# A change to a kernel

A Trainium2 kernel in raw Bass. Each change is traced through the code before it is run; then its result is given, and at the end why.

## The inputs

From the reference program:

~~~python
D_MODEL = 1024
BATCH = 1
SEQ = 512
DEPTH = 2
N_MIXERS = 2
HEAD_DIM = 64
N_HEADS = D_MODEL // HEAD_DIM
FOX_HEADS = N_HEADS
DSA_Q_HEADS = N_HEADS
DSA_KV_HEADS = 4
GROUP = DSA_Q_HEADS // DSA_KV_HEADS
IDX_HEADS = 8
IDX_DIM = 64
TOPK_MAX = 256
Q_BLOCK = 128
D_FF = 2816
CONV_WIDTH = 3
EPS = 1e-6
FORGET_BIAS = 3.0
N_FOX_LAYERS = (DEPTH + 1) // 2
N_DSA_LAYERS = DEPTH // 2
FOX_IN = 3 * FOX_HEADS * HEAD_DIM + FOX_HEADS
DSA_QW = DSA_Q_HEADS * HEAD_DIM
DSA_KVW = DSA_KV_HEADS * HEAD_DIM
DSA_SPLITS = [DSA_QW, DSA_QW + DSA_KVW, DSA_QW + 2 * DSA_KVW,
              DSA_QW + 2 * DSA_KVW + IDX_HEADS * IDX_DIM,
              DSA_QW + 2 * DSA_KVW + IDX_HEADS * IDX_DIM + IDX_DIM]
DSA_IN = DSA_SPLITS[-1] + IDX_HEADS
kernel_name = 'hybrid_fox_dsa_convffn'
_drawn_inputs = setup_inputs
def setup_inputs(seed: int = 0) -> dict:
    key = jax.random.key(seed)
    ks = jax.random.split(key, 24)
    f32 = jnp.float32
    def dense(k, shape, fan_in, mult=1.0):
        return jax.random.normal(k, shape, f32) * (mult * fan_in ** -0.5)
    def gain(k, shape):
        return 1.0 + 0.02 * jax.random.normal(k, shape, f32)
    return {
        'x': jax.random.normal(ks[0], (BATCH, SEQ, D_MODEL), f32),
        'c': jax.random.normal(ks[1], (BATCH, D_MODEL), f32),
        'w_ada': dense(ks[2], (DEPTH, D_MODEL, 6 * D_MODEL), D_MODEL, 0.5),
        'b_ada': 0.01 * jax.random.normal(ks[3], (DEPTH, 6 * D_MODEL), f32),
        'g_norm_mix': gain(ks[4], (DEPTH, D_MODEL)),
        'g_norm_ffn': gain(ks[5], (DEPTH, D_MODEL)),
        'fox_w_in': dense(ks[6], (N_FOX_LAYERS, D_MODEL, FOX_IN), D_MODEL),
        'fox_b_f': FORGET_BIAS + 0.1 * jax.random.normal(ks[7], (N_FOX_LAYERS, FOX_HEADS), f32),
        'fox_g_q': gain(ks[8], (N_FOX_LAYERS, HEAD_DIM)),
        'fox_g_k': gain(ks[9], (N_FOX_LAYERS, HEAD_DIM)),
        'fox_w_out': dense(ks[10], (N_FOX_LAYERS, FOX_HEADS * HEAD_DIM, D_MODEL), FOX_HEADS * HEAD_DIM),
        'dsa_w_in': dense(ks[11], (N_DSA_LAYERS, D_MODEL, DSA_IN), D_MODEL),
        'dsa_g_q': gain(ks[12], (N_DSA_LAYERS, HEAD_DIM)),
        'dsa_g_k': gain(ks[13], (N_DSA_LAYERS, HEAD_DIM)),
        'dsa_g_kidx': gain(ks[14], (N_DSA_LAYERS, IDX_DIM)),
        'dsa_w_out': dense(ks[15], (N_DSA_LAYERS, DSA_QW, D_MODEL), DSA_QW),
        'ffn_w_up': dense(ks[16], (DEPTH, D_MODEL, 2 * D_FF), D_MODEL),
        'ffn_conv_w': dense(ks[17], (DEPTH, CONV_WIDTH, D_FF), CONV_WIDTH),
        'ffn_conv_b': 0.01 * jax.random.normal(ks[18], (DEPTH, D_FF), f32),
        'ffn_w_down': dense(ks[19], (DEPTH, D_FF, D_MODEL), D_FF),
    }
def setup_inputs(seed=0):
    import zlib
    import numpy as np
    out = dict(_drawn_inputs(seed))
    spreads = {}
    factors = {'g_norm_ffn': 3.821,
     'fox_b_f': 28.328,
     'fox_g_q': 7.79,
     'fox_g_k': 6.145,
     'dsa_g_q': 33.493,
     'dsa_g_k': 31.774,
     'dsa_g_kidx': 10.534,
     'ffn_conv_b': 5.371}
    for name, (base, spread) in spreads.items():
        noise = np.random.default_rng([zlib.crc32(name.encode()), seed]).standard_normal(out[name].shape)
        drawn = base * np.exp(spread * noise) if base else spread * noise
        out[name] = __import__('jax').numpy.asarray(drawn.astype(out[name].dtype))
    for name, factor in factors.items():
        out[name] = (out[name] * factor).astype(out[name].dtype)
    return out
~~~

## The kernel

This version passes the check below. Parts that the changes do not touch are left out, as marked.

~~~python
from contextlib import ExitStack
import concourse.bass as bass
from concourse import mybir
F32 = mybir.dt.float32
F32R = mybir.dt.float32r
ALU = mybir.AluOpType
ACT = mybir.ActivationFunctionType
AX_X = mybir.AxisListType.X
ds = bass.ds
P = 128
D = 1024
L = 512
FT = D // P
TT = L // P
HD = 64
NH = D // HD
NKV = 4
IH = 8
TOPK = L // 4
FF = 2816
UT = FF // P
EPS = 1e-6
MASKED = -3.0e38
TAKEN = -3.4028235e38
C_ID, C_CAUSAL, C_BLOCK, C_EVEN, C_ODD, C_HEAD, C_ONE, C_EPS, C_N = 0, 128, 256, 258, 259, 260, 276, 277, 278
FOX_IN, FOX_OUT, FOX_UP, FOX_DOWN = 0, 12, 16, 38
DSA_IDX, DSA_K, DSA_Q, DSA_V, DSA_OUT, DSA_UP, DSA_DOWN = 49, 51, 52, 56, 57, 61, 83
LOADS = 94
UNIT = 1024
V_CONVW, V_CONVB, V_GMIX, V_GFFN, V_ROWS = 0, 66, 88, 96, 104
V_BADA, V_C = 0, 96
G_FOXQ, G_FOXK, G_DSAQ, G_DSAK, G_KIDX, G_BF, G_ROWS = 0, 1, 2, 3, 4, 5, 6
GAIN = [0, 16]
def two_layers(nc, x, c, w_ada, b_ada, g_norm_mix, g_norm_ffn, fox_w_in, fox_b_f, fox_g_q, fox_g_k,
# ... lines 35 to 37 left out
    with ctx:
        def sem(name):
            return ctx.enter_context(nc.semaphore(name))
        def sems(name, n):
            return [sem(f"{name}{i}") for i in range(n)]
        def sb(name, shape, dt=F32, stack=ctx):
            return stack.enter_context(nc.sbuf_tensor(name, shape, dt))
# ... lines 45 to 50 left out
        ada_raw = sb("ada_raw", [P, 2, D])
        ada_acc = sb("ada_acc", [P, D])
        nt = sb("nt", [P, 4, L])
        rbs = sb("rbs", [P, L])
        cst = sb("cst", [P, C_N])
# ... lines 56 to 73 left out
        with ExitStack() as att:
            qk = sb("qk", [P, 16, L], stack=att)
            probsT = sb("probsT", [P, 4, L], stack=att)
            oP = sb("oP", [P, 2, TT, P], stack=att)
            biasq = sb("biasq", [P, L], F32R, stack=att)
            biask = sb("biask", [P, L], stack=att)
            biaskh = sb("biaskh", [P, 2, L], F32R, stack=att)
            cum = sb("cum", [P, L], stack=att)
            cumh = sb("cumh", [P, L], F32R, stack=att)
            with ExitStack() as proj:
# ... lines 84 to 92 left out
                sml1 = sb("sml1", [P, FT, HD + IH], F32R, stack=proj)
                wT = sb("wT", [P, L], stack=proj)
            with ExitStack() as heads:
                qSh = sb("qSh", [P, 2, L], F32R, stack=heads)
                qSl = sb("qSl", [P, 2, L], F32R, stack=heads)
                kSh = sb("kSh", [P, 2, L], F32R, stack=heads)
                kSl = sb("kSl", [P, 2, L], F32R, stack=heads)
            sb("below_values", [P, 5 * 1024], stack=att)
            with ExitStack() as fox:
                v0 = sb("v0", [P, TT, D], stack=fox)
# ... lines 103 to 119 left out
        bank = [ctx.enter_context(nc.psum_tensor(f"bank{i}", [P, 512], F32)) for i in range(8)]
        ST, RB, MISC, ADA = bank[4], bank[5], bank[6], bank[7]
        cst_in, c_in, vec_in, x_in, alibi_in, out_done = (sem(n) for n in ("cst_in", "c_in", "vec_in", "x_in", "alibi_in", "out_done"))
        raw_in = sems("raw_in", 2)
        w_hi = sem("w_hi")
        w_split = sem("w_split")
        unit_used = sem("unit_used")
        ada_in = sems("ada_in", 4)
        ada_used = sem("ada_used")
# ... lines 129 to 139 left out
        t_ready, hf_ready, h_ready = sem("t_ready"), sem("hf_ready"), sem("h_ready")
# ... lines 141 to 150 left out
        normed = sems("normed", 2)
# ... lines 152 to 154 left out
        bias_ready = sems("bias_ready", 2)
        wT_ready, w_ready, w_taken = sem("wT_ready"), sem("w_ready"), sem("w_taken")
        is_ready, relu_done, weighed, tk, mask_ready = (sem(n) for n in ("is_ready", "relu_done", "weighed", "tk", "mask_ready"))
        qk_high, qs_ready, kb_ready = sem("qk_high"), sem("qs_ready"), sem("kb_ready")
        s_ready, max_done, p_ready = sem("s_ready"), sem("max_done"), sem("p_ready")
        pt_ready, ptd_done, pta_done = sem("pt_ready"), sem("ptd_done"), sem("pta_done")
        pv_done, rec_done, o_done = sem("pv_done"), sem("rec_done"), sem("o_done")
# ... lines 162 to 166 left out
        oT_ready, oT_done = sem("oT_ready"), sem("oT_done")
        waits_passed = sem("waits_passed")
        block = ctx.enter_context(nc.Block())
        def wait_alone(eng, semaphore, count):
            eng.wait_ge(semaphore, count)
            eng.sem_inc(waits_passed, 1)
        def half(tensor, h):
            return tensor[64 * (h % 2):64 * (h % 2) + 64]
        def pair_tiles(l, g, p):
            return qk[:, ds(2 * g + p, 1), :], qk[:, ds(8 + (2 * g + p if l == 0 else g), 1), :]
        def turned_bank(s):
            return bank[4 + (s + (s >= 4) + (s >= 12)) % 2]
        def pair_bank(p):
            return bank[5 - p]
        @block.sync
        def _(sp):
            def load(n, slot, src, first=False):
                if not first:
                    sp.wait_ge(w_split, 2 * n - 2)
                dst = raw[:, slot, :]
                sp.dma_start(dst.rearrange("p (k c) -> p k c", k=src.shape[1]), src).then_inc(raw_in[slot], 16)
            def load_cols(n, slot, w, col, first=False):
                load(n, slot, w.rearrange("(k p) c -> p k c", p=P)[:, :, ds(col, 256)], first)
            def load_rows(n, slot, w, k):
                load(n, slot, w.rearrange("(k p) c -> p k c", p=P)[:, ds(k, 2), :])
            def ada_slices(layer, q, part, ks=range(FT)):
                for k in ks:
                    sp.wait_ge(ada_used, 8 * q + k - 1)
                    sp.dma_start(ada_raw[:, k % 2, :], w_ada[layer, k * P:(k + 1) * P, ds(part * D, D)]).then_inc(ada_in[k % 2], 16)
            def ada_start(q):
                for k in range(FT):
                    if 8 * q + k >= 4:
                        sp.wait_ge(ada_used, 8 * q + k - 3)
                    sp.dma_start(v0[:, k % 4, :], w_ada[0, k * P:(k + 1) * P, q * D:(q + 1) * D]).then_inc(ada_in[k % 4], 16)
            sp.dma_start(cst[:], consts).then_inc(cst_in, 16)
            sp.dma_start(vrows[V_BADA:V_C, 2, :], b_ada.rearrange("l (m p) -> (l m) p", p=P)).then_inc(c_in, 16)
            sp.dma_start(vrows[V_C:V_ROWS, 2, :], c.rearrange("a (m p) -> (a m) p", p=P)).then_inc(c_in, 16)
            for t in range(TT):
                sp.dma_start(xtok[:, t, :], x[0, t * P:(t + 1) * P, :]).then_inc(x_in, 16)
            ada_start(0)
            load_cols(0, 0, fox_w_in[0], 0, first=True)
            for l in range(2):
                sp.dma_start(vrows[V_CONVW:V_CONVB, l, :], ffn_conv_w[l].rearrange("w (m p) -> (w m) p", p=P)).then_inc(vec_in, 16)
                sp.dma_start(vrows[V_CONVB:V_GMIX, l, :], ffn_conv_b[l].rearrange("(m p) -> m p", p=P)).then_inc(vec_in, 16)
                sp.dma_start(vrows[V_GMIX:V_GFFN, l, :], g_norm_mix[l].rearrange("(m p) -> m p", p=P)).then_inc(vec_in, 16)
                sp.dma_start(vrows[V_GFFN:V_ROWS, l, :], g_norm_ffn[l].rearrange("(m p) -> m p", p=P)).then_inc(vec_in, 16)
            for row, g, n in ((G_FOXQ, fox_g_q, 2), (G_FOXK, fox_g_k, 2), (G_DSAQ, dsa_g_q, 2), (G_DSAK, dsa_g_k, 2),
                              (G_KIDX, dsa_g_kidx, 2), (G_BF, fox_b_f, 8)):
                sp.dma_start(vrows[row:row + 1, 3, :].rearrange("a (e d) -> a e d", e=n),
                             g.unsqueeze(1).to_broadcast([1, n, P // n])).then_inc(vec_in, 16)
            sp.dma_start(smr0[:], fox_w_in[0].rearrange("(k p) c -> p k c", p=P)[:, :, 3 * D:3 * D + NH]).then_inc(sm_in[0], 16)
            ada_start(1)
            load_cols(1, 1, fox_w_in[0], 256, first=True)
            for s in range(2):
                load_cols(2 + s, s, fox_w_in[0], 512 + 256 * s)
            with sp.Fori(1, 4) as i:
                for s in range(2):
                    load_cols(2 * i + 2 + s, s, fox_w_in[0], 512 * i + 512 + 256 * s)
                    ada_slices(0, 1 + i, 1 + i, range(4 * s, 4 * s + 4))
            for i in range(2):
                for s in range(2):
                    if i == 0:
# ... lines 229 to 234 left out
            def mlp_loads(l, up, down):
                def columns(i, between=lambda e: None):
                    load_cols(up + 2 * i, up % 2, ffn_w_up[l], 256 * i)
                    between(0)
                    load_cols(up + 2 * i + 1, (up + 1) % 2, ffn_w_up[l], FF + 256 * i)
                    between(2)
                if l == 0:
                    columns(0)
                    with sp.Fori(0, 5) as j:
                        for e in range(2):
                            columns(2 * j + e + 1, lambda k: ada_slices(1, 7 + j, 1 + j, range(4 * e + k, 4 * e + k + 2)))
                else:
# ... lines 247 to 253 left out
            for j in range(2):
                load_cols(DSA_IDX + j, (DSA_IDX + j) % 2, dsa_w_in[0], 1536 + 256 * j)
            sp.wait_ge(x_done[2], FT)
            sp.dma_start(smr1[:], dsa_w_in[0].rearrange("(k p) c -> p k c", p=P)[:, :, 2048:2120]).then_inc(sm_in[1], 16)
            sp.dma_start(cum[:], alibi).then_inc(alibi_in, 16)
            load_cols(DSA_K, DSA_K % 2, dsa_w_in[0], 1024)
            for j in range(4):
# ... lines 261 to 265 left out
            for e in range(2):
                sp.wait_ge(oT_done, 4 * e + 4)
                sp.dma_start(out[0].rearrange("(t p) d -> p t d", p=P)[:, :, 512 * e:512 * e + 512],
                             outs[:, :, 512 * e:512 * e + 512]).then_inc(out_done, 16)
            sp.wait_ge(out_done, 32)
        @block.gpsimd
        def _(pool):
            def split(i, s, u, first):
                n = 2 * s + u
                src = raw[:, s, u * UNIT:(u + 1) * UNIT]
                if not first:
                    wait_alone(pool, unit_used, 4 * i + n - 3)
                pool.tensor_scalar(wh[:, n, :], src, 1.0, 1.0, ALU.mult, ALU.mult).then_inc(w_hi, 1)
                pool.wait_ge(w_hi, 4 * i + n + 1)
                pool.tensor_tensor(wl[:, n, :], src, wh[:, n, :].bitcast(F32), ALU.subtract).then_inc(w_split, 1)
            def split_loads(first, end):
                with pool.Fori(first // 2, end // 2) as i:
                    for s in range(2):
                        pool.wait_ge(raw_in[s], 16 * i + 16)
                        for u in range(2):
                            split(i, s, u, False)
            def split_heads(l):
                with pool.Fori(4 * l, 4 * l + 4) as i:
                    for p in range(2):
                        q, k = pair_tiles(l, i - 4 * l, p)
                        wait_alone(pool, qk_high, 4 * i + 2 * p + 2)
                        pool.tensor_tensor(qSl[:, p:p + 1, :], q, qSh[:, p:p + 1, :].bitcast(F32), ALU.subtract).then_inc(qs_ready, 1)
                        pool.tensor_tensor(kSl[:, p:p + 1, :], k, kSh[:, p:p + 1, :].bitcast(F32), ALU.subtract).then_inc(qs_ready, 1)
            for s in range(2):
                pool.wait_ge(raw_in[s], 16)
                for u in range(2):
                    split(0, s, u, True)
# ... lines 298 to 303 left out
        def _(pe):
            def mm3(dst, wa, wb, xa, xb, start, stop, signal=None):
                mm = pe.matmul(dst, wa, xa, start=start, stop=False)
                if signal:
                    mm.then_inc(signal, 1)
                pe.matmul(dst, wa, xb, start=False, stop=False)
                return pe.matmul(dst, wb, xa, start=False, stop=stop)
            def unit_cols(load, u):
                n = (2 * load + u) % 4
                return (wh[:, n, :].rearrange("p (k c) -> p k c", k=4), wl[:, n, :].rearrange("p (k c) -> p k c", k=4))
# ... lines 314 to 360 left out
            def ada(q):
                pe.wait_ge(ada_used, 8 * q + 8)
                for m in range(FT):
                    mm = pe.matmul(ADA[:, m:m + 1], ada_acc[:, m * P:(m + 1) * P], cst[:, C_ONE:C_ONE + 1], start=True, stop=True)
                mm.then_inc(ada_sum, 1)
            def norm(n):
                pe.wait_ge(sq_added, (FT - 1) * n + FT - 1)
                for t in range(TT):
                    mm = pe.matmul(ST[:, t:t + 1], nt[:, 0, t * P:(t + 1) * P], cst[:, C_ONE:C_ONE + 1], start=True, stop=True)
                mm.then_inc(ms_ready, 1)
                pe.wait_ge(nD, 5 * n + 5)
                for t in range(TT):
                    mm = pe.transpose(RB[:, t * P:(t + 1) * P], rbs[:, t * P:(t + 1) * P], ident)
                mm.then_inc(rms_ready, 1)
            def stat(l, te, t, rows=P):
                pe.wait_ge(hsq_ready[l], te + 1)
                if t > 0:
                    pe.wait_ge(hD[l], 4 * te - 3)
                for j in range(TT):
                    mm = pe.matmul(ST[:, 2 * j:2 * j + 2], sqb[0:rows, t % 2, j * P:(j + 1) * P], cst[0:rows, C_BLOCK:C_BLOCK + 2],
                                   start=True, stop=True)
                mm.then_inc(hms_ready[l], 1)
            def spread(l, te):
                pe.wait_ge(hrs_ready[l], te + 1)
                pe.wait_ge(normed[l], te)
                for j in range(TT):
                    mm = pe.transpose(RB[:, j * P:(j + 1) * P], rbs[:, j * P:(j + 1) * P], ident)
                mm.then_inc(hrb_ready[l], 1)
# ... lines 389 to 403 left out
            def attention(l):
                def scores(i, s):
                    h, t = divmod(s, TT)
                    n = (t + 1) * P
                    if t == 0:
                        pe.wait_ge(qs_ready, 4 * i + 2 * (h // 2) + 2)
                        pe.wait_ge(kb_ready, 4 * i + h + 1)
                    S = bank[s % 4]
                    tok = slice(t * P, (t + 1) * P)
                    mm3(S[:, 0:n], half(qSh, h)[:, h // 2, tok], half(qSl, h)[:, h // 2, tok],
                        half(kSh, h)[:, h // 2, 0:n], half(kSl, h)[:, h // 2, 0:n], True, False)
                    pe.matmul(S[:, 0:n], half(biasq, h)[:, tok], half(biaskh, h)[:, h % 2, 0:n], start=False, stop=False)
                    if l == 0:
                        mm = pe.matmul(S[:, t * P:n], ident_r[:], causal_r[:], start=False, stop=True)
                    else:
                        mm = pe.matmul(S[:, 0:n], ident_r[:], masked[:, t, 0:n], start=False, stop=True)
                    mm.then_inc(s_ready, 1)
                def wait_turned(i, s):
                    pe.wait_ge(pta_done if s % 2 else ptd_done, 8 * i + s // 2 + 1)
                def turn(i, s, first):
                    pe.wait_ge(p_ready, 16 * i + s + 1)
                    if s in (4, 12):
                        wait_turned(i, s - 1)
                    if s == 5 and not first:
                        pe.wait_ge(ol_done, 2 * i)
                    if s == 13:
                        pe.wait_ge(ol_done, 2 * i + 1)
                    for j in range(s % TT + 1):
                        mm = pe.transpose(turned_bank(s)[:, j * P:(j + 1) * P], probs[:, s % 4, j * P:(j + 1) * P], ident)
                    mm.then_inc(pt_ready, 1)
                def values(i, s, first):
                    h, t = divmod(s, TT)
                    wait_turned(i, s)
                    if t == 0 and (h >= 2 or not first):
                        pe.wait_ge(o_done, 4 * i + h - 1)
                    for j in range(t + 1):
                        vj = v0[:, j, ds(256 * i + HD * h, HD)] if l == 0 else v1[:, j, ds(HD * (i - 4), HD)]
                        mm = pe.matmul(bank[6 + h % 2][:, t * HD:(t + 1) * HD], probsT[:, s % 4, j * P:(j + 1) * P], vj,
                                       start=(j == 0), stop=(j == t))
                    mm.then_inc(pv_done, 1)
                def turn_pair(i, p):
                    pe.wait_ge(o_done, 4 * i + 2 * p + 2)
                    for t in range(TT):
                        mm = pe.transpose(pair_bank(p)[:, t * P:(t + 1) * P], oP[:, p, t, :], ident)
                    mm.then_inc(ot_ready, 1)
                def round_(i, first, last):
                    for s in range(16):
                        if s >= 2:
                            values(i, s - 2, first)
                        elif not first:
                            values(i - 1, s + 14, False)
                        turn(i, s, first)
                        if s < 13:
                            scores(i, s + 3)
                        elif not last:
                            scores(i + 1, s - 13)
                        if s == 3 and not first:
                            wait_turned(i, 2)
                            turn_pair(i - 1, 1)
                        if s == 11:
                            wait_turned(i, 10)
                            turn_pair(i, 0)
# ... lines 466 to 477 left out
            def out_proj(l, load):
                pe.wait_ge(ol_done, 8 * l + 8)
                for j in range(4):
                    rows_load(2 * l, load + j, load + j, lambda u: (hh[:, 2 * j + u, :], hl[:, 2 * j + u, :]), j == 0, j == 3)
# ... lines 482 to 484 left out
                def up_body(i):
                    pe.wait_ge(conv_done[l], 2 * i)
                    proj_tile(up, up + 2 * i, 0, bank[0][:], a_ready[l])
                    proj_tile(up, up + 2 * i, 1, bank[1][:], None)
                    pe.wait_ge(uf_done[l], 2 * i)
                    proj_tile(up + 1, up + 2 * i + 1, 0, bank[2][:], g_ready[l])
                    proj_tile(up + 1, up + 2 * i + 1, 1, bank[3][:], None)
# ... lines 492 to 503 left out
                def hidden(k):
                    return (uh[:, ds(k, 1), :].rearrange("p a n -> p (a n)"), ul[:, ds(k, 1), :].rearrange("p a n -> p (a n)"))
                def before(m):
                    if m == 0:
                        pe.wait_ge(uf_done[l], UT)
# ... lines 509 to 538 left out
            def gate_logits(k):
                mm = mm3(MISC[:], smh0[:, k, :], sml0[:, k, :], hh[:, k, :], hl[:, k, :], k == 0, k == FT - 1)
                if k == FT - 1:
                    mm.then_inc(f_ready, 1)
            first_loads(0, 0, [bank[b][:] for b in range(4)], (tile_ready[0], tile_ready[0]), gate_logits)
            stat(0, 0, 0)
            def beat(te, t):
                stat(0, te, t)
                spread(0, te - 1)
            def fox_tile(i, c_, middle=lambda: None):
                pe.wait_ge(taken[0], 4 * i + c_ - 3)
                proj_tile(c_ // 2, 2 * i + c_ // 2, c_ % 2, bank[c_][:], tile_ready[0], middle)
                beat(4 * i + c_ - 1, c_ + 3)
# ... lines 552 to 626 left out
        def _(act):
            one = cst[:, C_ONE:C_ONE + 1]
            def squares(n, m):
                act.wait_ge(x_done[n], m + 1)
                if m >= 3:
                    act.wait_ge(sq_added, (FT - 1) * n + m - 2)
                act.activation(nt[:, 0 if m == 0 else 1 + m % 2, :], xT[:, m, :], ACT.Square).then_inc(sq_ready, 1)
            def root(steps_d, steps_a, n_d, cols):
                act.wait_ge(steps_d, n_d)
                act.activation(rt[:, 0:cols], rv[:, 0:cols], ACT.Sqrt).then_inc(steps_a, 1)
            def modulate(n):
                root(nD, nA, 5 * n + 1, TT)
                act.wait_ge(mul_ready, n + 1)
                shift = 3 * n
                for k in range(FT):
                    act.wait_ge(t_ready, FT * n + k + 1)
                    args = dict(scale=mulA[:, n, k:k + 1], bias=mod[:, shift, k:k + 1])
                    act.activation(hh[:, k, :], nt[:, k % 2, :], ACT.Identity, **args)
                    if k >= 2:
                        act.wait_ge(h_ready, FT * n + k - 1)
                    act.activation(nt[:, 2 + k % 2, :], nt[:, k % 2, :], ACT.Identity, **args).then_inc(hf_ready, 1)
            def take(l, te, t, b, gain, sem_, count):
                act.wait_ge(sem_, count)
                if t >= 2:
                    act.wait_ge(hms_ready[l], te - 1)
                act.activation(sqb[:, t % 2, :], bank[b][:], ACT.Square).then_inc(hsq_ready[l], 1)
                if t >= 2:
                    act.wait_ge(normed[l], te - 1)
                act.activation(qg[:, t % 2, :], bank[b][:], ACT.Identity, scale=gain).then_inc(taken[l], 1)
            def attention(l):
                def probabilities(i, s):
                    n = (s % TT + 1) * P
                    act.wait_ge(max_done, 16 * i + s + 1)
                    act.activation(probs[:, s % 4, 0:n], bank[s % 4][:, 0:n], ACT.Exp, bias=nmax[:, s:s + 1],
                                   accum_out=rowsum[:, s:s + 1]).then_inc(p_ready, 1)
                def turned(i, s):
                    n = (s % TT + 1) * P
                    act.wait_ge(pt_ready, 16 * i + s + 1)
                    act.copy(probsT[:, s % 4, 0:n], turned_bank(s)[:, 0:n]).then_inc(pta_done, 1)
                def out_high(i, p):
                    act.wait_ge(ot_ready, 2 * i + p + 1)
                    act.copy(hh[:, ds(2 * (i - 4 * l) + p, 1), :], pair_bank(p)[:].rearrange("p (a n) -> p a n", a=1)).then_inc(oh_done, 1)
                def pair_high(g, p):
                    q, k = pair_tiles(l, g, p)
                    act.copy(qSh[:, p:p + 1, :], q).then_inc(qk_high, 1)
                    act.copy(kSh[:, p:p + 1, :], k).then_inc(qk_high, 1)
                def round_(i, first, last):
                    for s in range(16):
                        if s == 4 and not first:
                            out_high(i - 1, 1)
                        if s == 12:
                            out_high(i, 0)
                        if s % 2:
                            turned(i, s)
                        if s < 13:
                            probabilities(i, s + 3)
                        elif not last:
                            probabilities(i + 1, s - 13)
                        if s == 6 and not last:
                            pair_high(i - 4 * l + 1, 0)
                        if s == 14 and not last:
                            pair_high(i - 4 * l + 1, 1)
                act.wait_ge(normed[l], 16 if l == 0 else 11)
                pair_high(0, 0)
                pair_high(0, 1)
                for s in range(3):
                    probabilities(4 * l, s)
                round_(4 * l, True, False)
                with act.Fori(4 * l + 1, 4 * l + 3) as i:
                    round_(i, False, False)
                round_(4 * l + 3, False, True)
                out_high(4 * l + 3, 1)
# ... lines 699 to 727 left out
            def fox_tile(i, c_, first):
                tau = 4 * i + c_
                sem_, count = (tile_ready[0], 2 * i + c_ // 2 + 1) if c_ % 2 == 0 else (unit_used, 2 * (2 * i + c_ // 2) + 2)
                take(0, tau, c_ if first else c_ + 4, c_, gains[:, ds(GAIN[0] + tau, 1)], sem_, count)
                if not (first and c_ == 0):
                    root(hD[0], hA[0], 4 * (tau - 1) + 1, 8)
# ... lines 734 to 739 left out
            def take_v(l, je, load_e, dst, t):
                if t < TT - 1:
                    act.wait_ge(v_ready[l], 3 * je + t + 1)
                else:
                    act.wait_ge(unit_used, 2 * load_e + 2)
                act.copy(dst, bank[t][:, 0:256]).then_inc(taken[l], 1)
# ... lines 746 to 800 left out
        def _(dve):
            def add_squares(n, m):
                dve.wait_ge(sq_ready, FT * n + m + 1)
                if m >= 2:
                    dve.wait_ge(sq_added, (FT - 1) * n + m - 1)
                dve.tensor_tensor(nt[:, 0, :], nt[:, 0, :], nt[:, 1 + m % 2, :], ALU.add).then_inc(sq_added, 1)
            def mean_square(ready, count, steps, cols, width):
                dve.wait_ge(ready, count)
                dve.tensor_scalar(rv[:, 0:cols], ST[:, 0:cols], 1.0 / width, EPS, ALU.mult, ALU.add).then_inc(steps, 1)
# ... lines 810 to 823 left out
            def modulate(n):
# ... lines 825 to 832 left out
                for k in range(FT + 1):
# ... lines 834 to 837 left out
                    if k >= 1:
                        dve.wait_ge(hf_ready, FT * n + k)
                        dve.tensor_tensor(hl[:, k - 1, :], nt[:, 2 + (k - 1) % 2, :], hh[:, k - 1, :].bitcast(F32),
                                          ALU.subtract).then_inc(h_ready, 1)
            def residual(n, last_unit):
                gate = 6 * (n // 2) + (2 if n % 2 == 0 else 5)
                dve.wait_ge(ada_done, gate + 1)
                for m in range(FT):
# ... lines 846 to 849 left out
                    dve.scalar_tensor_tensor(out=xT[:, m, :], in0=bank[m][:], scalar=mod[:, gate, m:m + 1], in1=xT[:, m, :],
                                             op0=ALU.mult, op1=ALU.add).then_inc(x_done[n + 1], 1)
                    if n < 3 and m >= 2:
                        add_squares(n + 1, m - 1)
                if n < 3:
                    add_squares(n + 1, FT - 1)
            def ada_slice(q, k, start=False):
                if start:
                    src = v0[:, k % 4, :]
                    dve.wait_ge(ada_in[k % 4], 16 * (2 * q + k // 4 + 1))
                else:
                    src = ada_raw[:, k % 2, :]
                    dve.wait_ge(ada_in[k % 2], 16 * (4 * q + k // 2 - 3))
                if k == 0:
                    dve.tensor_scalar(ada_acc[:], src, csil[:, 0:1], None, ALU.mult).then_inc(ada_used, 1)
                else:
                    dve.wait_ge(ada_used, 8 * q + k)
                    dve.scalar_tensor_tensor(out=ada_acc[:], in0=src, scalar=csil[:, k:k + 1], in1=ada_acc[:],
                                             op0=ALU.mult, op1=ALU.add).then_inc(ada_used, 1)
            def ada_out(l, q, part):
                dve.wait_ge(ada_sum, q + 1)
                bias = vec[:, 2, V_BADA + 48 * l:V_BADA + 48 * l + 48].rearrange("p (q m) -> p q m", q=6)[:, ds(part, 1), :]
                dve.tensor_tensor(mod[:, ds(q, 1), :], ADA[:, 0:FT].rearrange("p (a m) -> p a m", a=1), bias, ALU.add).then_inc(ada_done, 1)
            def finish_tile(l, te, t, dst):
                dve.wait_ge(hrb_ready[l], te + 1)
                return dve.tensor_tensor(dst, qg[:, t % 2:t % 2 + 1, :], RB[:].rearrange("p (a n) -> p a n", a=1), ALU.mult).then_inc(normed[l], 1)
            def head_stats(l, te):
                mean_square(hms_ready[l], te + 1, hD[l], 8, float(HD))
            def head_newton(l, te):
                newton(hD[l], hA[l], 4 * te, te, 8, hrs_ready[l])
            def bias_rows(l):
                b = bias_step[l]
                dve.tensor_copy(cumh[:], cum[:]).then_inc(b, 1)
                dve.wait_ge(b, 1)
                dve.tensor_tensor(scr[:, 0, :], cum[:], cumh[:].bitcast(F32), ALU.subtract).then_inc(b, 1)
                dve.wait_ge(b, 2)
                dve.tensor_scalar(scr[:, 1, :], scr[:, 0, :], cst[:, C_ODD:C_ODD + 1], None, ALU.mult).then_inc(b, 1)
                dve.wait_ge(b, 3)
                dve.scalar_tensor_tensor(out=scr[:, 0, :], in0=cumh[:].bitcast(F32), scalar=cst[:, C_EVEN:C_EVEN + 1],
                                         in1=scr[:, 1, :], op0=ALU.mult, op1=ALU.add).then_inc(b, 1)
                dve.wait_ge(b, 4)
                for r in (0, 64):
# ... lines 892 to 895 left out
                op.then_inc(b, 1)
                dve.wait_ge(b, 5)
            def attention(l):
                def bias_head(i, h):
                    dve.tensor_scalar(half(biaskh, h)[:, h % 2, :], half(biask, h), half(cst, h)[:, ds(C_HEAD + 4 * (i - 4 * l) + h, 1)], None,
                                      ALU.mult).then_inc(kb_ready, 1)
                def row_max(i, s):
                    n = (s % TT + 1) * P
                    dve.wait_ge(s_ready, 16 * i + s + 1)
                    dve.tensor_reduce(nmax[:, s:s + 1], bank[s % 4][:, 0:n], AX_X, ALU.max, negate=True).then_inc(max_done, 1)
                def turned(i, s):
                    n = (s % TT + 1) * P
                    dve.wait_ge(pt_ready, 16 * i + s + 1)
                    dve.tensor_copy(probsT[:, s % 4, 0:n], turned_bank(s)[:, 0:n]).then_inc(ptd_done, 1)
                def head_out(i, h):
                    dve.wait_ge(pv_done, 16 * i + 4 * h + 4)
                    dve.reciprocal(rrec[:, 4 * h:4 * h + 4], rowsum[:, 4 * h:4 * h + 4]).then_inc(rec_done, 1)
                    dve.wait_ge(rec_done, 4 * i + h + 1)
                    dve.tensor_tensor(oP[:, h // 2, :, HD * (h % 2):HD * (h % 2) + HD],
                                      bank[6 + h % 2][:, 0:4 * HD].rearrange("p (t d) -> p t d", t=TT),
                                      rrec[:, 4 * h:4 * h + 4].unsqueeze(2).to_broadcast([P, TT, HD]), ALU.mult).then_inc(o_done, 1)
                def out_low(i, p):
                    dve.wait_ge(oh_done, 2 * i + p + 1)
                    dve.tensor_tensor(hl[:, ds(2 * (i - 4 * l) + p, 1), :], pair_bank(p)[:].rearrange("p (a n) -> p a n", a=1),
                                      hh[:, ds(2 * (i - 4 * l) + p, 1), :].bitcast(F32), ALU.subtract).then_inc(ol_done, 1)
                def round_(i, first, last):
                    for s in range(16):
                        if s % 2 == 0:
                            turned(i, s)
                        if s == 4 and not first:
                            out_low(i - 1, 1)
                        if s == 12:
                            out_low(i, 0)
                        if s < 13:
                            row_max(i, s + 3)
                        elif not last:
                            row_max(i + 1, s - 13)
                        if s == 1 and not first:
                            head_out(i - 1, 3)
                        if s in (5, 9, 13):
                            head_out(i, (s - 5) // 4)
                        if s in (2, 6):
                            bias_head(i, 2 + s // 4)
                        if s == 10 and not last:
                            bias_head(i + 1, 0)
                        if s == 13 and not last:
                            bias_head(i + 1, 1)
                i = 4 * l
                bias_head(i, 0)
                bias_head(i, 1)
                for s in range(3):
                    row_max(i, s)
                round_(i, True, False)
                with dve.Fori(4 * l + 1, 4 * l + 3) as i:
                    round_(i, False, False)
                i = 4 * l + 3
                round_(i, False, True)
                head_out(i, 3)
                out_low(i, 1)
            def mlp_layer(l, up, last_unit):
                n = 2 * l + 1
                modulate(n)
                col = vec[:, l, :]
                def up_body(i, slices=lambda: None):
                    for c_ in range(2):
                        tau = 2 * i + c_
                        dve.wait_ge(tap2[l], tau + 1)
                        dve.scalar_tensor_tensor(out=cv[:, c_, 1:L], in0=bank[c_][:, 0:L - 1], scalar=col[:, ds(V_CONVW + UT + tau, 1)],
                                                 in1=cv[:, c_, 1:L], op0=ALU.mult, op1=ALU.add).then_inc(tap1[l], 1)
                        dve.wait_ge(tap1[l], tau + 1)
                        dve.scalar_tensor_tensor(out=cv[:, c_, 2:L], in0=bank[c_][:, 0:L - 2], scalar=col[:, ds(V_CONVW + tau, 1)],
# ... lines 967 to 1004 left out
            def gain_cols(at, n, row, scale):
                return dve.tensor_scalar(gains[:, at:at + n], vec[:, 3, row:row + 1].to_broadcast([P, n]), scale, None, ALU.mult)
# ... lines 1007 to 1022 left out
            def forget_gates():
                dve.wait_ge(f_act, 4)
                dve.tensor_scalar(scr[:, 0, :], scr[:, 0, :], 0.0, None, ALU.min).then_inc(f_dve, 1)
                dve.wait_ge(f_dve, 1)
                dve.tensor_tensor(scr[:, 1, :], scr[:, 0, :], scr[:, 3, :], ALU.subtract).then_inc(f_dve, 1)
                dve.memset(scr[:, 2, :], 1.0).then_inc(f_dve, 1)
                dve.wait_ge(f_dve, 3)
                dve.tensor_tensor_scan(cum[:], scr[:, 2, :], scr[:, 1, :], 0.0, ALU.mult, ALU.add).then_inc(f_dve, 1)
                dve.wait_ge(f_dve, 4)
                bias_rows(0)
            def fox_body(i, first):
                for c_ in range(4):
                    tau = 4 * i + c_
                    if not (first and c_ == 0):
                        head_stats(0, tau - 1)
                    if not (first and c_ < 2):
                        finish_tile(0, tau - 2, c_, qk[:, ds(tau - 2, 1), :])
                    if not (first and c_ == 0):
                        head_newton(0, tau - 1)
                    if not first:
                        ada_slice(1 + i, 2 * c_)
                        ada_slice(1 + i, 2 * c_ + 1)
                if not first:
                    ada_out(0, 1 + i, 1 + i)
            fox_body(0, True)
# ... lines 1048 to 1094 left out
            def top_round(r):
                for t in range(3):
                    n = (t + 2) * P
                    dve.wait_ge(tk, 6 * r + 1 + t)
                    dve.max(top8[:, t, :], score[:, t, 0:n]).then_inc(tk, 1)
                for t in range(3):
                    n = (t + 2) * P
                    dve.wait_ge(tk, 6 * r + 4 + t)
                    dve.match_replace(score[:, t, 0:n], top8[:, t, :], score[:, t, 0:n], TAKEN).then_inc(tk, 1)
# ... lines 1104 to 1107 left out
            def key_heads(te, p):
                dve.wait_ge(hrb_ready[1], te + 1)
                for g in range(2):
                    src = slice(g * HD, (g + 1) * HD)
                    for e in range(2):
                        op = dve.tensor_tensor(qk[e * HD:(e + 1) * HD, 8 + 2 * p + g, :], qg[src, te % 2, :], RB[src, :], ALU.mult)
                op.then_inc(normed[1], 1)
            def dsa_slot(i, c_, first):
                tau = 4 * i + c_ + 3
                head_stats(1, tau - 1)
                if first and c_ < 2:
                    key_heads(tau - 2, tau - 3)
                else:
                    finish_tile(1, tau - 2, c_ + 1, qk[:, ds(tau - 5, 1), :])
                head_newton(1, tau - 1)
                for r in ((3,), (4, 5), (6,), (7, 8))[c_]:
                    top_round(6 * i + r)
# ... lines 1125 to 1145 left out
_INS = ["x", "c", "w_ada", "b_ada", "g_norm_mix", "g_norm_ffn", "fox_w_in", "fox_b_f", "fox_g_q", "fox_g_k",
# ... lines 1147 to 1164 left out
def kernel(**inputs):
# ... lines 1166 to 1171 left out
    for name, a in [(n, inputs[n]) for n in _INS] + list(zip(("consts", "alibi"), shape_constants())):
        a = _np.ascontiguousarray(a)
        arrays[f"in_{name}_dram"] = a
        args.append(nc.dram_tensor(f"in_{name}_dram", a.shape, _mybir.dt.from_np(a.dtype), kind="ExternalInput").ap())
    args.append(nc.dram_tensor("out_dram", (1, L, D), _mybir.dt.float32, kind="ExternalOutput").ap())
# ... lines 1177 to 1180 left out
~~~

## The check

Each version is built for the chip and then run in the instruction-level simulator with its race detector on. The run must end, and the outputs must be finite and agree with the reference within bounds. A version can fail by a data race, a semaphore race, a deadlock, NaN or inf, wrong values, a read of memory that it has not written, or a refusal by the build. The simulator fills memory that was never written with NaN and refuses most reads of bytes that still belong to an earlier tile.

## Change 1, to the kernel above

~~~diff
--- before.py
+++ after.py
@@ -77,7 +77,6 @@
             oP = sb("oP", [P, 2, TT, P], stack=att)
             biasq = sb("biasq", [P, L], F32R, stack=att)
             biask = sb("biask", [P, L], stack=att)
-            biaskh = sb("biaskh", [P, 2, L], F32R, stack=att)
             cum = sb("cum", [P, L], stack=att)
             cumh = sb("cumh", [P, L], F32R, stack=att)
             with ExitStack() as proj:
@@ -93,10 +92,10 @@
                 sml1 = sb("sml1", [P, FT, HD + IH], F32R, stack=proj)
                 wT = sb("wT", [P, L], stack=proj)
             with ExitStack() as heads:
-                qSh = sb("qSh", [P, 2, L], F32R, stack=heads)
-                qSl = sb("qSl", [P, 2, L], F32R, stack=heads)
-                kSh = sb("kSh", [P, 2, L], F32R, stack=heads)
-                kSl = sb("kSl", [P, 2, L], F32R, stack=heads)
+                qA = sb("qA", [P, 2, L], F32R, stack=heads)
+                kA = sb("kA", [P, 2, L], F32R, stack=heads)
+                qB = sb("qB", [P, 2, L], F32R, stack=heads)
+                kB = sb("kB", [P, 2, L], F32R, stack=heads)
             sb("below_values", [P, 5 * 1024], stack=att)
             with ExitStack() as fox:
                 v0 = sb("v0", [P, TT, D], stack=fox)
@@ -155,7 +154,7 @@
         bias_ready = sems("bias_ready", 2)
         wT_ready, w_ready, w_taken = sem("wT_ready"), sem("w_ready"), sem("w_taken")
         is_ready, relu_done, weighed, tk, mask_ready = (sem(n) for n in ("is_ready", "relu_done", "weighed", "tk", "mask_ready"))
-        qk_high, qs_ready, kb_ready = sem("qk_high"), sem("qs_ready"), sem("kb_ready")
+        s_high, s_low, s_rest = sem("s_high"), sem("s_low"), sem("s_rest")
         s_ready, max_done, p_ready = sem("s_ready"), sem("max_done"), sem("p_ready")
         pt_ready, ptd_done, pta_done = sem("pt_ready"), sem("ptd_done"), sem("pta_done")
         pv_done, rec_done, o_done = sem("pv_done"), sem("rec_done"), sem("o_done")
@@ -172,8 +171,16 @@
             eng.sem_inc(waits_passed, 1)
         def half(tensor, h):
             return tensor[64 * (h % 2):64 * (h % 2) + 64]
-        def pair_tiles(l, g, p):
-            return qk[:, ds(2 * g + p, 1), :], qk[:, ds(8 + (2 * g + p if l == 0 else g), 1), :]
+        def other(tensor, h):
+            return half(tensor, h + 1)
+        def head_tiles(l, g, h):
+            return half(qk, h)[:, ds(2 * g + h // 2, 1), :], half(qk, h)[:, ds(8 + (2 * g + h // 2 if l == 0 else g), 1), :]
+        def part(tensor, h):
+            return tensor[:, h % 2:h % 2 + 1, :]
+        def ada_slot(k, start):
+            if start:
+                return v0[:, k % 4, :]
+            return ada_raw[:, k % 4, :] if k % 4 < 2 else nt[:, 2 * (k % 4) - 4:2 * (k % 4) - 2, :].rearrange("p a n -> p (a n)")
         def turned_bank(s):
             return bank[4 + (s + (s >= 4) + (s >= 12)) % 2]
         def pair_bank(p):
@@ -189,21 +196,17 @@
                 load(n, slot, w.rearrange("(k p) c -> p k c", p=P)[:, :, ds(col, 256)], first)
             def load_rows(n, slot, w, k):
                 load(n, slot, w.rearrange("(k p) c -> p k c", p=P)[:, ds(k, 2), :])
-            def ada_slices(layer, q, part, ks=range(FT)):
+            def ada_slices(layer, q, part, ks=range(FT), start=False):
                 for k in ks:
-                    sp.wait_ge(ada_used, 8 * q + k - 1)
-                    sp.dma_start(ada_raw[:, k % 2, :], w_ada[layer, k * P:(k + 1) * P, ds(part * D, D)]).then_inc(ada_in[k % 2], 16)
-            def ada_start(q):
-                for k in range(FT):
-                    if 8 * q + k >= 4:
+                    if not (start and 8 * q + k < 4):
                         sp.wait_ge(ada_used, 8 * q + k - 3)
-                    sp.dma_start(v0[:, k % 4, :], w_ada[0, k * P:(k + 1) * P, q * D:(q + 1) * D]).then_inc(ada_in[k % 4], 16)
+                    sp.dma_start(ada_slot(k, start), w_ada[layer, k * P:(k + 1) * P, ds(part * D, D)]).then_inc(ada_in[k % 4], 16)
             sp.dma_start(cst[:], consts).then_inc(cst_in, 16)
             sp.dma_start(vrows[V_BADA:V_C, 2, :], b_ada.rearrange("l (m p) -> (l m) p", p=P)).then_inc(c_in, 16)
             sp.dma_start(vrows[V_C:V_ROWS, 2, :], c.rearrange("a (m p) -> (a m) p", p=P)).then_inc(c_in, 16)
             for t in range(TT):
                 sp.dma_start(xtok[:, t, :], x[0, t * P:(t + 1) * P, :]).then_inc(x_in, 16)
-            ada_start(0)
+            ada_slices(0, 0, 0, start=True)
             load_cols(0, 0, fox_w_in[0], 0, first=True)
             for l in range(2):
                 sp.dma_start(vrows[V_CONVW:V_CONVB, l, :], ffn_conv_w[l].rearrange("w (m p) -> (w m) p", p=P)).then_inc(vec_in, 16)
@@ -215,13 +218,14 @@
                 sp.dma_start(vrows[row:row + 1, 3, :].rearrange("a (e d) -> a e d", e=n),
                              g.unsqueeze(1).to_broadcast([1, n, P // n])).then_inc(vec_in, 16)
             sp.dma_start(smr0[:], fox_w_in[0].rearrange("(k p) c -> p k c", p=P)[:, :, 3 * D:3 * D + NH]).then_inc(sm_in[0], 16)
-            ada_start(1)
+            ada_slices(0, 1, 1, start=True)
             load_cols(1, 1, fox_w_in[0], 256, first=True)
             for s in range(2):
                 load_cols(2 + s, s, fox_w_in[0], 512 + 256 * s)
             with sp.Fori(1, 4) as i:
                 for s in range(2):
                     load_cols(2 * i + 2 + s, s, fox_w_in[0], 512 * i + 512 + 256 * s)
+                    sp.wait_ge(h_ready, FT)
                     ada_slices(0, 1 + i, 1 + i, range(4 * s, 4 * s + 4))
             for i in range(2):
                 for s in range(2):
@@ -240,6 +244,7 @@
                     between(2)
                 if l == 0:
                     columns(0)
+                    sp.wait_ge(h_ready, 2 * FT)
                     with sp.Fori(0, 5) as j:
                         for e in range(2):
                             columns(2 * j + e + 1, lambda k: ada_slices(1, 7 + j, 1 + j, range(4 * e + k, 4 * e + k + 2)))
@@ -286,11 +291,16 @@
                             split(i, s, u, False)
             def split_heads(l):
                 with pool.Fori(4 * l, 4 * l + 4) as i:
-                    for p in range(2):
-                        q, k = pair_tiles(l, i - 4 * l, p)
-                        wait_alone(pool, qk_high, 4 * i + 2 * p + 2)
-                        pool.tensor_tensor(qSl[:, p:p + 1, :], q, qSh[:, p:p + 1, :].bitcast(F32), ALU.subtract).then_inc(qs_ready, 1)
-                        pool.tensor_tensor(kSl[:, p:p + 1, :], k, kSh[:, p:p + 1, :].bitcast(F32), ALU.subtract).then_inc(qs_ready, 1)
+                    for h in range(4):
+                        k = head_tiles(l, i - 4 * l, h)[1]
+                        wait_alone(pool, s_high, 8 * i + 2 * h + 2)
+                        if h % 2:
+                            wait_alone(pool, s_low, 8 * i + 2 * h)
+                        pool.tensor_scalar(half(qB, h)[:, h % 2, :], half(qA, h)[:, h % 2, :].bitcast(F32), 1.0, 1.0, ALU.mult, ALU.mult).then_inc(s_low, 1)
+                        if h % 2:
+                            wait_alone(pool, s_low, 8 * i + 2 * h + 1)
+                        pool.tensor_tensor(part(half(kB, h), h), k, part(half(kA, h), h).bitcast(F32), ALU.subtract).then_inc(s_low, 1)
+                pool.wait_ge(s_low, 32 * (l + 1))
             for s in range(2):
                 pool.wait_ge(raw_in[s], 16)
                 for u in range(2):
@@ -406,13 +416,12 @@
                     h, t = divmod(s, TT)
                     n = (t + 1) * P
                     if t == 0:
-                        pe.wait_ge(qs_ready, 4 * i + 2 * (h // 2) + 2)
-                        pe.wait_ge(kb_ready, 4 * i + h + 1)
+                        pe.wait_ge(s_low, 8 * i + 2 * h + 2)
+                        pe.wait_ge(s_rest, 12 * i + 3 * h + 3)
                     S = bank[s % 4]
                     tok = slice(t * P, (t + 1) * P)
-                    mm3(S[:, 0:n], half(qSh, h)[:, h // 2, tok], half(qSl, h)[:, h // 2, tok],
-                        half(kSh, h)[:, h // 2, 0:n], half(kSl, h)[:, h // 2, 0:n], True, False)
-                    pe.matmul(S[:, 0:n], half(biasq, h)[:, tok], half(biaskh, h)[:, h % 2, 0:n], start=False, stop=False)
+                    pe.matmul(S[:, 0:n], qA[:, h % 2, tok], kA[:, h % 2, 0:n], start=True, stop=False)
+                    pe.matmul(S[:, 0:n], qB[:, h % 2, tok], kB[:, h % 2, 0:n], start=False, stop=False)
                     if l == 0:
                         mm = pe.matmul(S[:, t * P:n], ident_r[:], causal_r[:], start=False, stop=True)
                     else:
@@ -666,10 +675,10 @@
                 def out_high(i, p):
                     act.wait_ge(ot_ready, 2 * i + p + 1)
                     act.copy(hh[:, ds(2 * (i - 4 * l) + p, 1), :], pair_bank(p)[:].rearrange("p (a n) -> p a n", a=1)).then_inc(oh_done, 1)
-                def pair_high(g, p):
-                    q, k = pair_tiles(l, g, p)
-                    act.copy(qSh[:, p:p + 1, :], q).then_inc(qk_high, 1)
-                    act.copy(kSh[:, p:p + 1, :], k).then_inc(qk_high, 1)
+                def head_high(g, h):
+                    q, k = head_tiles(l, g, h)
+                    act.copy(part(half(qA, h), h), q).then_inc(s_high, 1)
+                    act.copy(part(half(kA, h), h), k).then_inc(s_high, 1)
                 def round_(i, first, last):
                     for s in range(16):
                         if s == 4 and not first:
@@ -682,13 +691,13 @@
                             probabilities(i, s + 3)
                         elif not last:
                             probabilities(i + 1, s - 13)
-                        if s == 6 and not last:
-                            pair_high(i - 4 * l + 1, 0)
-                        if s == 14 and not last:
-                            pair_high(i - 4 * l + 1, 1)
+                        if s in (0, 4):
+                            head_high(i - 4 * l, 2 + s // 4)
+                        if s in (8, 12) and not last:
+                            head_high(i - 4 * l + 1, s // 4 - 2)
                 act.wait_ge(normed[l], 16 if l == 0 else 11)
-                pair_high(0, 0)
-                pair_high(0, 1)
+                head_high(0, 0)
+                head_high(0, 1)
                 for s in range(3):
                     probabilities(4 * l, s)
                 round_(4 * l, True, False)
@@ -854,12 +863,8 @@
                 if n < 3:
                     add_squares(n + 1, FT - 1)
             def ada_slice(q, k, start=False):
-                if start:
-                    src = v0[:, k % 4, :]
-                    dve.wait_ge(ada_in[k % 4], 16 * (2 * q + k // 4 + 1))
-                else:
-                    src = ada_raw[:, k % 2, :]
-                    dve.wait_ge(ada_in[k % 2], 16 * (4 * q + k // 2 - 3))
+                src = ada_slot(k, start)
+                dve.wait_ge(ada_in[k % 4], 16 * (2 * q + k // 4 + 1))
                 if k == 0:
                     dve.tensor_scalar(ada_acc[:], src, csil[:, 0:1], None, ALU.mult).then_inc(ada_used, 1)
                 else:
@@ -896,9 +901,14 @@
                 op.then_inc(b, 1)
                 dve.wait_ge(b, 5)
             def attention(l):
-                def bias_head(i, h):
-                    dve.tensor_scalar(half(biaskh, h)[:, h % 2, :], half(biask, h), half(cst, h)[:, ds(C_HEAD + 4 * (i - 4 * l) + h, 1)], None,
-                                      ALU.mult).then_inc(kb_ready, 1)
+                def head_rest(i, h):
+                    q = head_tiles(l, i - 4 * l, h)[0]
+                    dve.wait_ge(s_high, 8 * i + 2 * h + 1)
+                    dve.tensor_tensor(part(other(qA, h), h), q, part(half(qA, h), h).bitcast(F32), ALU.subtract).then_inc(s_rest, 1)
+                    dve.wait_ge(s_high, 8 * i + 2 * h + 2)
+                    dve.tensor_copy(other(kA, h)[:, h % 2, :], half(kA, h)[:, h % 2, :]).then_inc(s_rest, 1)
+                    dve.tensor_scalar(other(kB, h)[:, h % 2, :], other(biask, h), other(cst, h)[:, ds(C_HEAD + 4 * (i - 4 * l) + h, 1)], None,
+                                      ALU.mult).then_inc(s_rest, 1)
                 def row_max(i, s):
                     n = (s % TT + 1) * P
                     dve.wait_ge(s_ready, 16 * i + s + 1)
@@ -935,14 +945,14 @@
                         if s in (5, 9, 13):
                             head_out(i, (s - 5) // 4)
                         if s in (2, 6):
-                            bias_head(i, 2 + s // 4)
-                        if s == 10 and not last:
-                            bias_head(i + 1, 0)
-                        if s == 13 and not last:
-                            bias_head(i + 1, 1)
+                            head_rest(i, 2 + s // 4)
+                        if s in (10, 14) and not last:
+                            head_rest(i + 1, s // 4 - 2)
                 i = 4 * l
-                bias_head(i, 0)
-                bias_head(i, 1)
+                dve.wait_ge(normed[l], 16 if l == 0 else 11)
+                for h in range(2):
+                    dve.tensor_copy(other(qB, h)[:, h, :], other(biasq, h))
+                    head_rest(i, h)
                 for s in range(3):
                     row_max(i, s)
                 round_(i, True, False)
@@ -1040,8 +1050,8 @@
                     if not (first and c_ == 0):
                         head_newton(0, tau - 1)
                     if not first:
-                        ada_slice(1 + i, 2 * c_)
-                        ada_slice(1 + i, 2 * c_ + 1)
+                        for k in (range(0, 3), range(3, 6), range(6, 8), ())[c_]:
+                            ada_slice(1 + i, k)
                 if not first:
                     ada_out(0, 1 + i, 1 + i)
             fox_body(0, True)
~~~

### Trace

1. Hunks in order.
- `biaskh` (4 KiB) goes. `qSh/qSl/kSh/kSl` become `qA/kA/qB/kB`, same shapes and `heads` stack.
- Semaphores `qk_high, qs_ready, kb_ready` become `s_high, s_low, s_rest`.
- New helpers `other`, `head_tiles`, `part`, `ada_slot` (two `ada_raw` slots, two in `nt`).
- `ada_start` merges into `ada_slices`, four deep over `ada_in[0..3]`. Waits on `h_ready` of FT and 2*FT are added on SP.
- Pool's `split_heads` now runs per head: `qB` and `kB` own halves, count `s_low`.
- PE `scores`: two K=128 matmuls replace `mm3` plus a bias matmul.
- Act: `head_high` per head at s=0, 4, 8, 12.
- DVE: one count formula in `ada_slice`; `head_rest` replaces `bias_head`; `biasq` copied into `qB`; slices regrouped 3/3/2.

2. Algebra. For h=0, slot 0, `qA` rows 0-63 hold q high (Act) and rows 64-127 q low (DVE subtract). `kA` holds k high in both halves. The product is qh·kh + ql·kh. `qB` holds qh and `biasq`; `kB` holds k low and scaled `biask`, giving qh·kl + bias. That is the old four-matmul sum. For h=1 the halves swap in slot 1.

3. Does the bias hold in the opposite half? The old code read `half(biasq, h)` for h=0 and 1, so all 128 rows are written, and `bias_rows` loops `for r in (0, 64)`. Whether `cst` column C_HEAD+h selects the same rows in both halves depends on `shape_constants`, which is left out, as is the body of that loop. No printed line contradicts duplication. This remains an unseen dependence.

4. Operand legality. DVE's subtract takes `q` and `half(qA,h)`, both on half h, and writes the other half; both SBUF inputs start in one quadrant, so the Trainium skill's held/hang rule for differing quadrants is not met. The scale takes `other(biask,h)` and `other(cst,h)`, again one half. Pool's `k` and `kA` share a half, and no PSUM is touched. Shapes: `part(...)` is [64,1,512] against `ds(...,1)` [64,1,512]; the two-dimensional forms are [64,512] on both sides. In layer 1 the key tile is 8+g, with keys duplicated on both halves by `key_heads`' loop over `e`.

5. `s_high` counts. Act makes two per head, eight per i: prologue heads 0, 1; then s=0 head 2, s=4 head 3, s=8 and s=12 heads 0, 1 of i+1. For i=0 head 2 ends at 6 = 8*0+2*2+2; for i=3 head 3 ends at 32; layer 1 begins at i=4 with 34 = 8*4+2. Pool makes two per head: PE waits 2, 4, 6, 8; the final Pool wait of 32*(l+1) equals 4*8 per layer. `s_rest` has three per head: PE waits 3, 6, 9, 12, then 15 for i=1. Each has one incrementing engine.

6. Can Act overwrite slot 0 while head 0 is being read? `head_high(g, 2)` at s=0 follows `probabilities(i, 3)`, waiting for max_done 16i+4. DVE raised that after s_ready 16i+4, attached to the last matmul of scores(i,3). Those scores had waited for `s_low` and `s_rest`, so Pool and DVE reads are done. At s=4 the score waited on is 7, at s=8 it is 11, at s=12 it is 15: heads 1, 2, 3 each finished. Pool inherits this through `s_high`.

7. DVE's own writes: `head_rest(i,2)` at s=2 follows row_max(i,3) at s=0; s=6 follows row_max 7 at s=4; s=10 follows row_max 11; s=14 follows row_max 15. No overwrite is ahead of its reader.

8. The `biasq` copies have no increment. Does PE see them? The later `head_rest` operations on the same strict-FIFO engine increment `s_rest`, and the copies precede them; passing `key_heads` signals four operations through its last one. The hazard named by the skill, a same-engine read after write, does not arise between copy and `head_rest`, as they share no written bytes (`head_rest` writes `qA`, `kA`, `kB`). The copy's source is complete at `dve.wait_ge(b, 5)`. In layer 1 the rewrite of `qB` follows DVE's row maxima of all layer 0 scores.

9. Deadlock in the round? PE needs head 2 at its s=5 (scores 8). DVE supplies it at s=2 once Act passed s=0, which needs only row_max(i,3). Head 3 is needed at PE s=9; Act gives it at s=4, DVE at s=6. Head 0 of i+1 is needed at PE s=13; Act s=8, DVE s=10. Head 1 is needed at PE s=1 of the next round; Act s=12, DVE s=14 after row_max(i+1,1), whose scores PE issues at s=14. Act's s=12 waits, `out_high` then probabilities 15, are met by PE's s=11 `turn_pair` and DVE's s=12. No cycle.

10. Pool's odd-head waits: h=1 waits s_low 8i+2, then 8i+3, both raised by Pool's preceding operations. Reachable.

11. Ada counts. Per q, each of four semaphores gets two increments: q=2, k=2 needs 16*(4+0+1)=80, after q=0, 1 gave 64. k=7, q=11 needs 16*24. SP waits `8q+k-3`, so slot k%4's previous occupant, slice 8q+k-4, has been consumed.

12. `nt` as load space: k%4=2 gives `nt[:,0:2]`, k%4=3 gives `nt[:,2:4]`, each 1024 columns. The first such load is guarded by `h_ready` FT. DVE's last increment follows its reads of `nt[2+..]`, and `hf_ready` before it covers Act's reads. Later, Act's `squares(1, m)` waits x_done[1], raised by DVE in `residual(0)`, after DVE's earlier slices. Slices for q≥7 wait for `h_ready` 2*FT, so norm 1 and modulate 1 are over. The SP lines for q=5 and 6 are left out, partly in the v loads; the counts require them contiguous.

13. Do the extra SP waits stall? modulate(0) needs q=0, 1, already issued; modulate(1) needs loads already issued. In fox_body(i), c_=1 takes k=3..5; k=4 follows load 2i+3, waiting w_split 4i+4, which needs Pool's split of load 2i+1 and PE's tiles through load 2i-1. These depend on DVE work on earlier tiles. It drains.

14. Space and aliasing. Removing 4 KiB shifts `cum`, `proj`, `heads`, `v0` together, so their overlaps are unchanged. Overlaps with tensors in left-out lines cannot be formed. Act now writes `kA` where Pool wrote `qSl`, after `normed`; DVE writes `qB` after it too. The printed lines show no reader left outstanding. Names `qk_high`, `ada_start` and `biaskh` have no remaining printed use.

15. Weighing: no fault was followed to an end. The riskiest access is DVE and Act writing a reused slot, closed by the s_ready/max_done chain of `probabilities(i, s + 3)`; next is the load into `nt`, closed by `sp.wait_ge(h_ready, FT)`. Doubt remains in the C_HEAD constants per half and hidden overlaps. The forecast is a pass.

Verdict before the run: it passes the check (chance of passing: 80 in 100).

### Result

The version passed the check.

## Why change 1 passed

A near version failed with a data race:

~~~text
RaceCondition: Serialization hazard (Pool instruction with Q7 core 4 writing SBUF partitions 64-79 then Pool instruction with Q7 core 0 writing SBUF partitions 64-79): the earlier instruction is Pool instruction #61 and engine Pool is only synchronized with Pool instructions through #60 when the current instruction issues; two Q7 cores both reading, or both writing, the same 16 SBUF partitions at the same time can corrupt data and hang the Pool engine (seen on trn2 hardware). Make the Pool engine wait for the earlier instruction's completion before it issues the current one.
Earlier instruction:
[cut]
~~~

From that version to this one:

~~~diff
--- before.py
+++ after.py
@@ -293,9 +293,13 @@
                 with pool.Fori(4 * l, 4 * l + 4) as i:
                     for h in range(4):
-                        q, k = head_tiles(l, i - 4 * l, h)
-                        wait_alone(pool, s_high, 8 * i + 2 * h + 1)
-                        pool.tensor_tensor(part(other(qA, h), h), q, part(half(qA, h), h).bitcast(F32), ALU.subtract).then_inc(s_low, 1)
+                        k = head_tiles(l, i - 4 * l, h)[1]
                         wait_alone(pool, s_high, 8 * i + 2 * h + 2)
+                        if h % 2:
+                            wait_alone(pool, s_low, 8 * i + 2 * h)
+                        pool.tensor_scalar(half(qB, h)[:, h % 2, :], half(qA, h)[:, h % 2, :].bitcast(F32), 1.0, 1.0, ALU.mult, ALU.mult).then_inc(s_low, 1)
+                        if h % 2:
+                            wait_alone(pool, s_low, 8 * i + 2 * h + 1)
                         pool.tensor_tensor(part(half(kB, h), h), k, part(half(kA, h), h).bitcast(F32), ALU.subtract).then_inc(s_low, 1)
+                pool.wait_ge(s_low, 32 * (l + 1))
             for s in range(2):
                 pool.wait_ge(raw_in[s], 16)
@@ -899,6 +903,7 @@
             def attention(l):
                 def head_rest(i, h):
+                    q = head_tiles(l, i - 4 * l, h)[0]
                     dve.wait_ge(s_high, 8 * i + 2 * h + 1)
-                    dve.tensor_copy(half(qB, h)[:, h % 2, :], half(qA, h)[:, h % 2, :]).then_inc(s_rest, 1)
+                    dve.tensor_tensor(part(other(qA, h), h), q, part(half(qA, h), h).bitcast(F32), ALU.subtract).then_inc(s_rest, 1)
                     dve.wait_ge(s_high, 8 * i + 2 * h + 2)
                     dve.tensor_copy(other(kA, h)[:, h % 2, :], half(kA, h)[:, h % 2, :]).then_inc(s_rest, 1)
~~~

The easiest place to break is Pool's move between instructions on all 128 partitions (`split`, on `wh[:, n, :]` and `wl[:, n, :]`) and instructions on one half. Cores are counted from the operand's start partition. A `split` therefore gives partitions 64-79 to core 4, while an operand starting at 64 gives them to core 0.

The message states the rule: two Q7 cores must not both read, or both write, the same 16 partitions without a wait for the earlier completion. The GPSIMD page adds that consecutive Pool instructions are no barrier.

In the near version the first Pool operation for h=0 wrote `part(other(qA, h), h)`, which starts at 64, after waiting only on `s_high`, an Act count. The pair was likely the last `split` write and that subtract.

Now h=0 writes `half(qB, h)` and `half(kB, h)` from partition 0, where the core map matches `split`. The first start-64 write, h=1, waits for `wait_alone(pool, s_low, 8 * i + 2 * h)`, that is 8i+2, Pool's own completions, which also cover the earlier `split`. The subtract moved to DVE.

On the way out, `pool.wait_ge(s_low, 32 * (l + 1))` orders h=3's start-64 writes before later full-width Pool work; its absence alone was not run. The kernel before the change used full-width `qSl[:, p:p + 1, :]`, so its map did not shift in `split_heads`.

The trace in hindsight. The forecast was right, but the deciding risk was not examined. Steps 6 and 7, on slot reuse, carried the verdict. Step 10 treated Pool's own `s_low` waits only as "Reachable" and did not ask why an engine waits for itself; step 5 did the same for the final wait. The core-to-partition question never arose.

Step 3 rested on the unseen `shape_constants` and part of `bias_rows`; step 12 on SP lines for q=5 and 6; step 14 on unseen overlaps. The pass settles these for the simulator's check: the bias columns serve both halves and the aliasing shows no race. It settles nothing about the chip.

To carry over. When Pool work changes from full-width operands to operands starting at partition 64, map each operand's partitions to cores from its start, and find the wait on Pool's own completion at every switch, into the half-width run and out of it.
